# Placement of the post-norm gain multiply for the last accumulator block, between the shared accumulator tail and the final store

A Trainium2 kernel in Tile, reviewed for correctness before it was run.

## The reference

~~~python
import math
import jax, jax.numpy as jnp
from jax import lax
import numpy as np
D_MODEL = 2048
BATCH = 1
SEQ = 256
DEPTH = 2
CHUNK = 64
Q_BLOCK = 128
N_MIXERS = 2
N_ATTN = (DEPTH + 1) // 2
N_RWKV = DEPTH // 2
DA_HEADS = 8
DA_HEAD_DIM = D_MODEL // DA_HEADS // 2
DA_V_DIM = 2 * DA_HEAD_DIM
ROT_DIM = DA_HEAD_DIM // 4
ROPE_THETA = 500000.0
DA_SUBLN_EPS = 1e-5
RW_HEAD = 64
RW_HEADS = D_MODEL // RW_HEAD
LORA_DECAY = 96
LORA_A = 96
LORA_GATE = 256
GN_EPS = 64e-5
FFN = 4 * D_MODEL
EPS = 1e-6
NEG_INF = -1e30
kernel_name = "hybrid_diffattn_rwkv7_sqrelu_stream"
def rms_norm(x, g, eps=EPS):
    xf = x.astype(jnp.float32)
    y = xf * lax.rsqrt(jnp.mean(xf * xf, axis=-1, keepdims=True) + eps)
    return (y * g.astype(jnp.float32)).astype(x.dtype)
def rope_partial(x, pos):
    half = ROT_DIM // 2
    inv_freq = ROPE_THETA ** (-jnp.arange(half, dtype=jnp.float32) * (2.0 / ROT_DIM))
    ang = pos[:, None] * inv_freq[None, :]
    cos = jnp.cos(ang)[None, :, None, :].astype(x.dtype)
    sin = jnp.sin(ang)[None, :, None, :].astype(x.dtype)
    x1 = x[..., :half]
    x2 = x[..., half:ROT_DIM]
    xp = x[..., ROT_DIM:]
    return jnp.concatenate([x1 * cos - x2 * sin, x2 * cos + x1 * sin, xp], axis=-1)
def diff_attention(h, wq, wk, wv, wo, lam_vecs, subln_g, lambda_init):
    B, S, _ = h.shape
    q = (h @ wq).reshape(B, S, 2 * DA_HEADS, DA_HEAD_DIM)
    k = (h @ wk).reshape(B, S, 2 * DA_HEADS, DA_HEAD_DIM)
    v = (h @ wv).reshape(B, S, DA_HEADS, DA_V_DIM)
    pos = jnp.arange(S, dtype=jnp.float32)
    q = rope_partial(q, pos) * (DA_HEAD_DIM ** -0.5)
    k = rope_partial(k, pos)
    lv = lam_vecs.astype(jnp.float32)
    lam = jnp.exp(jnp.sum(lv[0] * lv[1])) - jnp.exp(jnp.sum(lv[2] * lv[3])) + lambda_init
    outs = []
    for qb in range(S // Q_BLOCK):
        q0 = qb * Q_BLOCK
        k_end = q0 + Q_BLOCK
        s = jnp.einsum('bqhd,bkhd->bhqk', q[:, q0:k_end], k[:, :k_end]).astype(jnp.float32)
        q_chunk = (q0 + jnp.arange(Q_BLOCK)) // CHUNK
        k_chunk = jnp.arange(k_end) // CHUNK
        allowed = k_chunk[None, :] <= q_chunk[:, None]
        s = jnp.where(allowed[None, None], s, NEG_INF)
        p = jax.nn.softmax(s, axis=-1).reshape(B, DA_HEADS, 2, Q_BLOCK, k_end)
        pd = (p[:, :, 0] - lam * p[:, :, 1]).astype(v.dtype)
        outs.append(jnp.einsum('bhqk,bkhe->bqhe', pd, v[:, :k_end]))
    o = jnp.concatenate(outs, axis=1)
    o = rms_norm(o, subln_g, DA_SUBLN_EPS) * (1.0 - lambda_init)
    return o.reshape(B, S, DA_HEADS * DA_V_DIM) @ wo
def rwkv7_time_mix(h, mix, wr, wk, wv, wo, w0, w1, w2, a0, a1, a2, g1, g2,
                   k_k, k_a, r_k, lnx_g, lnx_b):
    B, S, D = h.shape
    f32 = jnp.float32
    xx = jnp.pad(h, ((0, 0), (1, 0), (0, 0)))[:, :-1] - h
    xr = h + xx * mix[0]
    xw = h + xx * mix[1]
    xk = h + xx * mix[2]
    xv = h + xx * mix[3]
    xa = h + xx * mix[4]
    xg = h + xx * mix[5]
    r = xr @ wr
    w = -jax.nn.softplus(-(w0 + jnp.tanh(xw @ w1) @ w2)) - 0.5
    k = xk @ wk
    v = xv @ wv
    a = jax.nn.sigmoid(a0 + (xa @ a1) @ a2)
    g = jax.nn.sigmoid(xg @ g1) @ g2
    def heads(t):
        return t.reshape(B, S, RW_HEADS, RW_HEAD).astype(f32)
    kk = heads(k * k_k)
    kk = kk / jnp.maximum(jnp.sqrt(jnp.sum(kk * kk, axis=-1, keepdims=True)), 1e-12)
    k = k * (1.0 + (a - 1.0) * k_a)
    r_h, k_h, v_h, a_h = heads(r), heads(k), heads(v), heads(a)
    decay = jnp.exp(-jnp.exp(heads(w)))
    def step(state, inp):
        rt, wt, kt, vt, kkt, at = inp
        sa = jnp.einsum('bhvk,bhk->bhv', state, -kkt)
        state = (state * wt[:, :, None, :]
                 + sa[..., None] * (kkt * at)[:, :, None, :]
                 + vt[..., None] * kt[:, :, None, :])
        yt = jnp.einsum('bhvk,bhk->bhv', state, rt)
        return state, yt
    xs = tuple(jnp.moveaxis(t, 1, 0) for t in (r_h, decay, k_h, v_h, kk, a_h))
    state0 = jnp.zeros((B, RW_HEADS, RW_HEAD, RW_HEAD), f32)
    _, y = lax.scan(step, state0, xs)
    y = jnp.moveaxis(y, 0, 1)
    mu = jnp.mean(y, axis=-1, keepdims=True)
    var = jnp.mean(jnp.square(y - mu), axis=-1, keepdims=True)
    y = ((y - mu) * lax.rsqrt(var + GN_EPS)).reshape(B, S, D)
    y = y * lnx_g.astype(f32) + lnx_b.astype(f32)
    bonus = jnp.sum(r_h * k_h * r_k.astype(f32), axis=-1, keepdims=True) * v_h
    out = (y + bonus.reshape(B, S, D)).astype(h.dtype) * g
    return out @ wo
def sqrelu_mlp(h, w1, w2):
    u = jax.nn.relu(h @ w1)
    return (u * u) @ w2
def setup_inputs(seed: int = 0) -> dict:
    key = jax.random.key(seed)
    ks = iter(jax.random.split(key, 48))
    f32 = jnp.float32
    def nrm(shape, scale):
        return jax.random.normal(next(ks), shape, f32) * scale
    def gain(shape):
        return 1.0 + 0.02 * jax.random.normal(next(ks), shape, f32)
    D = D_MODEL
    sd = D ** -0.5
    return {
        "x": nrm((BATCH, SEQ, D), 1.0),
        "g_pre_mix": gain((DEPTH, D)),
        "g_post_mix": gain((DEPTH, D)),
        "g_pre_ffn": gain((DEPTH, D)),
        "g_post_ffn": gain((DEPTH, D)),
        "ffn_w1": nrm((DEPTH, D, FFN), sd),
        "ffn_w2": nrm((DEPTH, FFN, D), FFN ** -0.5),
        "da_wq": nrm((N_ATTN, D, 2 * DA_HEADS * DA_HEAD_DIM), sd),
        "da_wk": nrm((N_ATTN, D, 2 * DA_HEADS * DA_HEAD_DIM), sd),
        "da_wv": nrm((N_ATTN, D, DA_HEADS * DA_V_DIM), sd),
        "da_wo": nrm((N_ATTN, DA_HEADS * DA_V_DIM, D), sd),
        "da_lambda": nrm((N_ATTN, 4, DA_HEAD_DIM), 0.1),
        "da_subln": gain((N_ATTN, DA_V_DIM)),
        "rw_mix": jax.random.uniform(next(ks), (N_RWKV, 6, D), f32),
        "rw_wr": nrm((N_RWKV, D, D), sd),
        "rw_wk": nrm((N_RWKV, D, D), sd),
        "rw_wv": nrm((N_RWKV, D, D), sd),
        "rw_wo": nrm((N_RWKV, D, D), sd),
        "rw_w0": jax.random.uniform(next(ks), (N_RWKV, D), f32, -6.0, -1.0),
        "rw_w1": nrm((N_RWKV, D, LORA_DECAY), sd),
        "rw_w2": nrm((N_RWKV, LORA_DECAY, D), 0.1 * LORA_DECAY ** -0.5),
        "rw_a0": nrm((N_RWKV, D), 0.1),
        "rw_a1": nrm((N_RWKV, D, LORA_A), sd),
        "rw_a2": nrm((N_RWKV, LORA_A, D), 0.1 * LORA_A ** -0.5),
        "rw_g1": nrm((N_RWKV, D, LORA_GATE), sd),
        "rw_g2": nrm((N_RWKV, LORA_GATE, D), LORA_GATE ** -0.5),
        "rw_kk": 0.85 + 0.05 * jax.random.normal(next(ks), (N_RWKV, D), f32),
        "rw_ka": gain((N_RWKV, D)),
        "rw_rk": nrm((N_RWKV, RW_HEADS, RW_HEAD), 0.1),
        "rw_lnx_g": gain((N_RWKV, D)),
        "rw_lnx_b": nrm((N_RWKV, D), 0.01),
    }
def reference(x, g_pre_mix, g_post_mix, g_pre_ffn, g_post_ffn, ffn_w1, ffn_w2,
              da_wq, da_wk, da_wv, da_wo, da_lambda, da_subln,
              rw_mix, rw_wr, rw_wk, rw_wv, rw_wo, rw_w0, rw_w1, rw_w2,
              rw_a0, rw_a1, rw_a2, rw_g1, rw_g2, rw_kk, rw_ka, rw_rk,
              rw_lnx_g, rw_lnx_b):
    for i in range(DEPTH):
        j = i // N_MIXERS
        hn = rms_norm(x, g_pre_mix[i])
        if i % N_MIXERS == 0:
            lambda_init = 0.8 - 0.6 * math.exp(-0.3 * i)
            m = diff_attention(hn, da_wq[j], da_wk[j], da_wv[j], da_wo[j],
                               da_lambda[j], da_subln[j], lambda_init)
        else:
            m = rwkv7_time_mix(hn, rw_mix[j], rw_wr[j], rw_wk[j], rw_wv[j], rw_wo[j],
                               rw_w0[j], rw_w1[j], rw_w2[j], rw_a0[j], rw_a1[j], rw_a2[j],
                               rw_g1[j], rw_g2[j], rw_kk[j], rw_ka[j], rw_rk[j],
                               rw_lnx_g[j], rw_lnx_b[j])
        x = x + rms_norm(m, g_post_mix[i])
        hn = rms_norm(x, g_pre_ffn[i])
        x = x + rms_norm(sqrelu_mlp(hn, ffn_w1[i], ffn_w2[i]), g_post_ffn[i])
    return x
_drawn_inputs = setup_inputs
def setup_inputs(seed=0):
    import zlib
    import numpy as np
    out = dict(_drawn_inputs(seed))
    spreads = {}
    factors = {'g_pre_ffn': 2.836,
     'g_post_ffn': 3.187,
     'da_subln': 8.956,
     'rw_w1': 8.0,
     'rw_w2': 8.0,
     'rw_lnx_g': 45.592,
     'rw_lnx_b': 64.0,
     'g_post_mix': 2.849,
     'rw_a0': 3.927,
     'rw_a1': 4.36,
     'rw_a2': 4.276,
     'rw_ka': 2.841,
     'rw_rk': 3.976}
    for name, (base, spread) in spreads.items():
        noise = np.random.default_rng([zlib.crc32(name.encode()), seed]).standard_normal(out[name].shape)
        drawn = base * np.exp(spread * noise) if base else spread * noise
        out[name] = __import__('jax').numpy.asarray(drawn.astype(out[name].dtype))
    for name, factor in factors.items():
        out[name] = (out[name] * factor).astype(out[name].dtype)
    return out
~~~

## The kernel before

This version passed the check below.

Parts that the change does not touch are left out, as marked.

~~~python
import math
from contextlib import ExitStack, contextmanager
import numpy as np
import concourse.bass as bass
import concourse.tile as tile
from concourse import mybir
from concourse._compat import with_exitstack
F32 = mybir.dt.float32
F32R = mybir.dt.float32r
I32 = mybir.dt.int32
AF = mybir.ActivationFunctionType
ALU = mybir.AluOpType
AX = mybir.AxisListType
PSUM = bass.MemoryType.PSUM
D = 2048
S = 256
P = 128
KT = D // P
FFN = 4 * D
EPS = 1e-6
SUBLN_EPS = 1e-5
GN_EPS = 64e-5
HD = 128
ROT = 32
RAW = 4
DECAY_C = math.exp(-0.5)
VECS = ["gm0", "gm1", "gf0", "gf1", "mix0", "mix1", "mix2", "mix3", "mix4", "mix5", "w0", "a0", "kk", "ka", "rk", "lng", "lnb"]
class Kern:
    def __init__(self, ctx, tc, a, upto):
# ... lines 30 to 32 left out
        self.cp = ctx.enter_context(tc.tile_pool(name="const", bufs=1))
        self.wp = ctx.enter_context(tc.tile_pool(name="wts", bufs=1))
        self.sm = ctx.enter_context(tc.tile_pool(name="small", bufs=1))
        top = ctx.enter_context(tc.tile_pool(name="top", bufs=1, side="right"))
        self.top = top.tile([P, 120], F32, name="top")
        self.pp = None
        vec = self.cp.tile([P, len(VECS), KT], F32, name="vec")
        nc.scalar.dma_start(vec, a["vec"])
        self.vec = {n: vec[:, i, :] for i, n in enumerate(VECS)}
        self.ident = self.cp.tile([P, P], F32, name="ident")
        nc.gpsimd.dma_start(self.ident, a["c_id"])
        self.ones = self.cp.tile([P, P], F32, name="ones")
        nc.gpsimd.memset(self.ones, 1.0)
        V_ = self.vec
        half = self.cp.tile([P, 5, KT], F32, name="halfv")
# ... lines 48 to 58 left out
    def banks(self, ctx, name, **roles):
        self.pp = ctx.enter_context(self.tc.tile_pool(name=name, bufs=1, space=PSUM))
        self.roles = roles
    def ps(self, role):
        return self.pp.tile([P, 512], F32, name="ps_" + role, tag=role, bufs=self.roles[role])
    def shifted(self, pool, name, o=448):
        t = pool.tile([P, 1024 + 128], F32R, name=name)
        return t[:, o // 4:o // 4 + 1024].rearrange("p (k t) -> p k t", k=4)
    def small(self, n, name):
        return self.sm.tile([P, n], F32, name=name, tag="sm", bufs=48)
# ... lines 69 to 83 left out
    def pair(self):
        return tuple(self.wp.tile([P, 1024], F32R, name="w" + y, tag="w" + y, bufs=4) for y in ("hi", "lo"))
    def parts(self, hi, lo, src, x, eng=None):
        self.nc.scalar.copy(hi[:, x], src[:, x])
        (eng or self.nc.vector).tensor_tensor(lo[:, x], src[:, x], hi[:, x].bitcast(F32), op=ALU.subtract)
    def raw(self, dram):
        out = []
        for x in range(0, dram.shape[-1], 1024):
            w = min(1024, dram.shape[-1] - x)
            raw = self.wp.tile([P, 1024], F32, name="raw", tag="raw", bufs=RAW)[:, :w]
# ... lines 94 to 125 left out
    def row(self, pool, dram, tag="row", bufs=1, width=D):
        r = pool.tile([P, width], F32, name=tag, tag=tag, bufs=bufs)
        self.nc.sync.dma_start(r, dram.partition_broadcast(P))
        return r
    def gains(self, pool, dram):
        def load(c, queue=self.nc.gpsimd):
            g = pool.tile([P, 512], F32, name="gpost", tag="gpost", bufs=2)
            queue.dma_start(g, dram[c * 512:c * 512 + 512].partition_broadcast(P))
            return g
        self.gain = {c: load(c, self.nc.sync) for c in range(2)}
        self.load_gain = load
    def beside(self, gen, delay=0):
# ... lines 138 to 174 left out
        return e
    def mm_b(self, ps, XH, XL, unit, kt0, first, last):
        for m in range(2):
            for half in range(2):
                e = self.mm_bh(ps, XH, XL, unit[half], kt0 // 4 + half, m, first and half == 0, last and half == 1)
                self.tick()
        return e
    def kick(self):
        if not self.due:
            return []
        self.due = False
        with self.behind(self.done):
            return [self.nc.tensor.matmul(self.ps("d")[:, :8], lhsT=self.ident, rhs=self.ident[:, :8], start=True, stop=True)]
    def mm_bh(self, ps, XH, XL, half, c, m, first, last, ks=range(4)):
        nc = self.nc
        wh, wl = (w.rearrange("p (k c) -> p k c", k=4) for w in half)
        cl = slice(m * P, (m + 1) * P)
        for k in ks:
            xh, xl = XH[c][:, k, :], XL[c][:, k, :]
            with self.behind(*self.kick()):
                nc.tensor.matmul(ps[m], lhsT=wh[:, k, cl], rhs=xh, start=first and k == 0, stop=False)
            nc.tensor.matmul(ps[m], lhsT=wh[:, k, cl], rhs=xl, start=False, stop=False)
            e = nc.tensor.matmul(ps[m], lhsT=wl[:, k, cl], rhs=xh, start=False, stop=last and k == 3)
        return e
    def proj_b(self, w, XH, XL, evac, panels=range(8), roles=("mm",), kicks=()):
        for pn in panels:
            self.due = pn in kicks
            ps = [self.ps(roles[pn % len(roles)])[:, :S] for _ in range(2)]
            for u in range(2):
                self.done = self.mm_b(ps, XH, XL, self.unit(w[pn, u]), 8 * u, u == 0, u == 1)
            for m in range(2):
                evac(pn * 2 + m, ps[m])
    def open_x(self, ctx, name, side):
        self.xp = ctx.enter_context(self.tc.tile_pool(name=name, bufs=1, side=side))
        return [self.xp.tile([P, 2, 512], F32, name=f"{name}{c}") for c in range(4)]
    def open_acc(self, ctx, name):
        ap = ctx.enter_context(self.tc.tile_pool(name=name, bufs=1, side="right"))
        self.acc = [ap.tile([P, 2, 512], F32, name=f"{name}{c}") for c in range(4)]
    def square(self, src, ss, scale=1.0):
        junk = self.xp.tile([P, 512], F32, name="junk", tag="junk")[:, :src.shape[-1]]
        return self.nc.scalar.activation(junk, src, AF.Square, scale=scale, accum_out=ss)
    def rms(self, src, t):
        ss = self.small(4, "ss")
        for c in range(4):
            self.sqi = self.square(src[c][:, t, :], ss[:, c:c + 1])
        return self.rms_scale(ss, 1, D, EPS, "pre", 4)
    def spread(self, rs, tmp, role, bufs=1):
        nc = self.nc
        pb = self.ps(role)[:, :S]
        for t in range(2):
            nc.tensor.transpose(pb[:, t * P:(t + 1) * P], rs[t].to_broadcast([P, P]), self.ident)
        return pb
    def gained(self, hi, lo, src, g):
        return (self.nc.scalar.activation(hi, src, AF.Copy, scale=g),
                self.nc.vector.scalar_tensor_tensor(lo, src, g, hi.bitcast(F32), op0=ALU.mult, op1=ALU.subtract))
    @contextmanager
    def behind(self, *ins):
        with ExitStack() as ctx:
            for i in ins:
                ctx.enter_context(self.tc.issue_after(i.ins))
            yield
    def acc_add(self, c, ps, first):
        nc, acc = self.nc, self.acc[c]
        for t in range(2):
            if first:
                nc.scalar.copy(acc[:, t, :], ps[t])
            else:
                nc.vector.tensor_tensor(acc[:, t, :], ps[t], acc[:, t, :], op=ALU.add)
    def acc_last(self, c, ps, xs=None, tmp=None):
        for t in range(2):
            self.acc_tail(c, t, slice(0, 512), ps[t], xs, tmp)
    def acc_tail(self, c, t, x, ps, xs, tmp):
        nc, at = self.nc, self.acc[c][:, t, x]
        if (c, t) == (0, 0):
            self.pss = [self.small(5, "pss") for _ in range(2)]
            self.mom = [[self.small(5, "mom") for _ in range(3)] for _ in range(2)]
            self.got = [0, 0]
            self.tails = [None, None]
        n = self.got[t]
        self.got[t] += 1
        if xs:
            xx, xa, aa = (m[:, n:n + 1] for m in self.mom[t])
            xt = xs[c][:, t, x]
            self.square(xt, xx, D ** -0.5)
        nc.vector.tensor_tensor(at, ps[:, x], at, op=ALU.add)
        self.square(at, self.pss[t][:, n:n + 1])
        if xs or x.start == 0:
            nc.vector.tensor_tensor(at, at, self.gain[c][:, x], op=ALU.mult)
        if t and x.stop == 512 and c < 2:
            self.gain[c + 2] = self.load_gain(c + 2)
        if xs:
            junk = tmp.tile([P, 512], F32, name="junkv", tag="junkv", bufs=1)[:, x]
            e = nc.vector.scalar_tensor_tensor(junk, xt, 2.0 / D, at, op0=ALU.mult, op1=ALU.mult, accum_out=xa)
            self.tails[t] = e, self.square(at, aa, D ** -0.5)
    def rms_ahead(self, t):
        nc, r, n = self.nc, self.post[t], self.got[t]
        xx, xa, aa = (self.small(1, "mom1") for _ in range(3))
        for dst, src in zip((xx, xa, aa), self.mom[t]):
            nc.vector.tensor_reduce(dst, src[:, :n], axis=AX.X, op=ALU.add)
        nc.vector.tensor_scalar_add(xx, xx, EPS)
        v = self.small(1, "pre_v")
        nc.vector.tensor_scalar(v, aa, r, xa, op0=ALU.mult, op1=ALU.add)
        nc.vector.tensor_scalar(v, v, r, xx, op0=ALU.mult, op1=ALU.add)
        nc.vector.tensor_scalar_max(v, v, EPS)
        return self.rsqrt(v, 1, "pre")
    def postnorm(self, xs, after=None, ahead=False):
        nc, acc = self.nc, self.acc
        rs, self.post, self.next = [], [], []
        for t in range(2):
            rs.append(self.rms_scale(self.pss[t][:, :self.got[t]], 1, D, EPS, "post", 4))
            self.post.append(rs[t])
            if ahead:
                with self.behind(self.tails[t][0]):
                    self.next.append(self.rms_ahead(t))
        dg = []
        def part(ps, n, src, right, first, last):
            for t in range(2):
                for k in range(2):
                    x = slice((2 * (n % 2) + k) * P, (2 * (n % 2) + k + 1) * P)
                    nc.tensor.matmul(ps[:, k, t * P:(t + 1) * P], lhsT=src[n // 2][:, t, x], rhs=right[t],
                                     start=first and t + k == 0, stop=last and t + k == 2)
        def turn(n, role):
            ps = self.ps(role).rearrange("p (k t) -> p k t", k=2)
            part(ps, n, xs, [self.ident] * 2, True, False)
            def finish():
                if not dg:
                    for t in range(2):
                        dg.append(self.xp.tile([P, P], F32, name=f"dgp{t}"))
                        self.dgi = nc.vector.tensor_scalar_mul(dg[t], self.ident, rs[t])
                part(ps, n, acc, dg, False, True)
                return ps
            return finish
        def diagonals(t, room):
            both = self.small(1, "both")
            nc.vector.tensor_tensor(both, rs[t], self.next[t], op=ALU.mult)
            dg.append(self.xp.tile([P, P], F32, name=f"dgp{t}"))
            dg.append(room)
            for d, sc in zip(dg[-2:], (self.next[t], both)):
                self.dgi = nc.vector.tensor_scalar_mul(d, self.ident, sc)
        def scaled(ps, n, t):
            for k in range(2):
                x = slice((2 * (n % 2) + k) * P, (2 * (n % 2) + k + 1) * P)
                for y, src in enumerate((xs, acc)):
                    nc.tensor.matmul(ps[:, k, t * P:(t + 1) * P], lhsT=src[n // 2][:, t, x], rhs=dg[2 * t + y],
                                     start=t + k + y == 0, stop=t + k + y == 3)
        def turned(n, role):
            ps = self.ps(role).rearrange("p (k t) -> p k t", k=2)
            for t in range(2):
                for k in range(2):
                    x = slice((2 * (n % 2) + k) * P, (2 * (n % 2) + k + 1) * P)
                    nc.tensor.transpose(ps[:, k, t * P:(t + 1) * P], xs[n // 2][:, t, x], self.ident)
            return ps
        def update(c, t, aside=False):
            if aside:
                nc.scalar.activation(acc[c][:, t, :], acc[c][:, t, :], AF.Copy, scale=rs[t])
                return nc.gpsimd.tensor_tensor(xs[c][:, t, :], acc[c][:, t, :], xs[c][:, t, :], op=ALU.add)
            return nc.vector.scalar_tensor_tensor(xs[c][:, t, :], acc[c][:, t, :], rs[t], xs[c][:, t, :],
                                                  op0=ALU.mult, op1=ALU.add)
        return turn, turned, update, after, (diagonals, scaled)
    def attention(self, xs):
        nc, a, tc = self.nc, self.a, self.tc
        with ExitStack() as ctx:
            ac = ctx.enter_context(tc.tile_pool(name="at_c", bufs=1))
            vp = ctx.enter_context(tc.tile_pool(name="at_v", bufs=1))
            tmp = ctx.enter_context(tc.tile_pool(name="at_t", bufs=2))
            xhl = ctx.enter_context(tc.tile_pool(name="at_x", bufs=1))
            qkv = ctx.enter_context(tc.tile_pool(name="at_q", bufs=10))
            XH, XL = [], []
            xt = [vp.tile([P, 4, S], F32, name="xt", tag="v", bufs=4) for _ in range(4)]
            pb = self.ps("mm")
            ps0 = [pb[:, S * m:S * m + S] for m in range(2)]
            loads = []
            for c in range(4):
                XH.append(self.shifted(xhl, f"xh{c}"))
                XL.append(self.shifted(xhl, f"xl{c}"))
                raw = self.wp.tile([P, 1024], F32, name="raw", tag="raw", bufs=RAW)
# ... lines 351 to 364 left out
            cst = ac.tile([P, 768], F32, name="cst")
            amask, rc, rsn = cst[:, 0:256], cst[:ROT, 256:512], cst[:ROT, 512:768]
            RB = ac.tile([P, S], F32, name="rb")
# ... lines 368 to 374 left out
            def swapped(t):
                sw = tmp.tile([ROT, 4, S], F32, name="sw", tag="sw", bufs=1)
# ... lines 377 to 384 left out
            QK = [[qkv.tile([P, 4, S], F32, name=f"{n}{c}", tag="qk") for n in "qk"] for c in range(4)]
            Q, K = ([x[i] for x in QK] for i in range(2))
# ... lines 387 to 410 left out
            pr = ac.tile([P, 2, 128], F32, name="pr")
# ... lines 412 to 421 left out
            V, OH, OL = [], [], []
            for c in range(4):
# ... lines 424 to 426 left out
                v = vp.tile([P, 2, 512], F32, name="v", tag="v", bufs=4)
# ... lines 428 to 432 left out
                OH.append(qkv.tile([P, 4, S], F32R, name="oh", tag="qk"))
                OL.append(qkv.tile([P, 4, S], F32R, name="ol", tag="qk"))
# ... lines 435 to 437 left out
            self.gains(ctx.enter_context(tc.tile_pool(name="at_g", bufs=1, side="right")), a["gpost"][0])
# ... lines 439 to 447 left out
    def attn_pair(self, j, qb, Q, K, V, OH, OL, amask, rq, nlam, gsub, tmp):
# ... lines 449 to 455 left out
        s = tmp.tile([P, 2, S], F32, name="s", tag="s")[:, :, :ke]
# ... lines 457 to 467 left out
        pd = tmp.tile([P, S], F32, name="pd", tag="pd")[:, :ke]
# ... lines 469 to 474 left out
        pdT = tmp.tile([P, S], F32, name="pdT", tag="pdT")[:, :ke]
# ... lines 476 to 482 left out
        junk = tmp.tile([P, 256], F32, name="junk2", tag="pd2")
# ... lines 484 to 486 left out
        on = tmp.tile([P, 256], F32, name="on", tag="on")
# ... lines 488 to 497 left out
    def ffn(self, i, xs, fin, store=None):
        nc, a, tc = self.nc, self.a, self.tc
        w1, w2 = a["ffn1"][i], a["ffn2"][i]
        with ExitStack() as ctx:
            pool = ctx.enter_context(tc.tile_pool(name=f"ff{i}", bufs=8))
            tmp = ctx.enter_context(tc.tile_pool(name=f"ff{i}_t", bufs=2))
            xhl = ctx.enter_context(tc.tile_pool(name=f"ff{i}_x", bufs=1))
            XH, XL = ([self.shifted(xhl, f"fx{y}{c}") for c in range(4)] for y in "hl")
# ... lines 506 to 535 left out
            RB = xhl.tile([P, S], F32, name="frb")
# ... lines 537 to 539 left out
            if after:
                after()
                self.open_acc(ctx, f"acc{i}")
            for fb in range(4):
                UH, UL = [], []
                def evac(m, ps):
                    m = m % 16
                    if m % 4 == 0:
                        UH.append(pool.tile([P, 4, S], F32R, name="uh", tag="pan"))
                        UL.append(pool.tile([P, 4, S], F32R, name="ul", tag="pan"))
                    r = tmp.tile([P, S], F32, name="r", tag="r", bufs=3)
# ... lines 551 to 559 left out
                if fb == 3:
                    self.gains(ctx.enter_context(tc.tile_pool(name=f"ff{i}_g", bufs=1, side="right")), a["gpostf"][i])
# ... lines 562 to 593 left out
    def rwkv(self, xs, fin, xctx, pctx):
        nc, a, tc = self.nc, self.a, self.tc
        outer = ExitStack()
        pool = outer.enter_context(tc.tile_pool(name="rw", bufs=1))
        self.tri = pool.tile([P, P], F32, name="tri")
        nc.gpsimd.dma_start(self.tri, a["c_rw"][:, 0:P])
        V_ = self.vec
        self.HG = tuple(pool.tile([P, 2, S], F32R, name=f"hg{y}") for y in "hl")
        self.PL = [pool.tile([P, 4, 4], F32, name=f"PL{g}") for g in range(4)]
        self.bon = [pool.tile([P, 2, 8], F32, name=f"bon{g}") for g in range(4)]
        dr = outer.enter_context(tc.tile_pool(name="rwd", bufs=1, space=bass.MemoryType.DRAM))
        xd = [dr.tile([P, 2, 512], F32, name=f"xd{c}") for c in range(4)]
        self.kbd = [dr.tile([P, 4, 4, 64], F32, name=f"kbd{c}") for c in range(8)]
        self.ard = [dr.tile([P, 8, 2, 64], F32, name=f"ard{c}") for c in range(8)]
        self.md = [dr.tile([P, 32, 32], F32, name=f"md{i}") for i in range(2)]
        self.ttd = [dr.tile([P, 32, 32], F32, name=f"ttd{i}") for i in range(2)]
        self.tnd = [dr.tile([64, 32, 32], F32, name=f"tnd{i}") for i in range(2)]
# ... lines 611 to 614 left out
        with ExitStack() as kc:
            rp = kc.enter_context(tc.tile_pool(name="rr", bufs=1))
            cst = rp.tile([P, 880], F32, name="rcst")
# ... lines 618 to 621 left out
            self.HW, self.HA = (tuple(rp.tile([P, 1, S], F32R, name=f"h{x}{y}") for y in "hl") for x in "wa")
            R = [rp.tile([P, 4, S], F32, name=f"r{c}") for c in range(4)]
            mix = kc.enter_context(tc.tile_pool(name="rmix", bufs=8))
            with ExitStack() as ctx:
                lt = ctx.enter_context(tc.tile_pool(name="rp_l", bufs=2))
                xp = ctx.enter_context(tc.tile_pool(name="rp_x", bufs=1))
                pj = ctx.enter_context(tc.tile_pool(name="rp", bufs=1))
                XX = [xp.tile([P, 4, S], F32, name=f"xx{c}") for c in range(4)]
                HN = [pj.tile([P, 4, S + 1], F32, name=f"hnT{c}") for c in range(4)]
                tmp = ctx.enter_context(tc.tile_pool(name="rp_t", bufs=6))
# ... lines 632 to 636 left out
                def mixed(i, c):
                    m = tmp.tile([P, 4, S], F32, name="m", tag="m")
# ... lines 639 to 642 left out
                def pair(mp, tag):
                    return tuple([mp.tile([P, 4, S], F32R, name=f"m{y}", tag=tag, bufs=8) for _ in range(4)] for y in "hl")
                def mixed_split(i, mp, tag, eng=nc.vector):
                    MH, ML = pair(mp, tag)
# ... lines 647 to 649 left out
                def lora(i, w, n, hid):
                    M = [mixed(i, c) for c in range(4)]
# ... lines 652 to 659 left out
                    for m in range(n):
                        t = lt.tile([P, S], F32, name="t", tag="t")
# ... lines 662 to 667 left out
                MH, ML = pair(mix, "mix")
# ... lines 669 to 678 left out
                dgr = lt.tile([P, S], F32, name="dgr", tag="t")
# ... lines 680 to 696 left out
                for c in range(4):
                    m = tmp.tile([P, 4, S], F32, name="m", tag="m")
# ... lines 699 to 752 left out
                xvp = vctx.enter_context(tc.tile_pool(name="rxv", bufs=1, side="right"))
# ... lines 754 to 756 left out
                VH, VL = mixed_split(3, xvp, "xv")
# ... lines 758 to 762 left out
                MH, ML = mixed_split(2, mix, "mix")
            inv = vctx.enter_context(tc.tile_pool(name="rinv", bufs=1, side="right"))
            tmp = kc.enter_context(tc.tile_pool(name="rk_t", bufs=1))
            kcur = [None]
            def ev_k(m, ps):
                g, q = m // 4, (m // 2) % 2
                if m % 2 == 0:
                    kcur[0] = tmp.tile([P, 2, S], F32, name="kr", tag="kr")
# ... lines 771 to 773 left out
            v0 = inv.tile([P, 2, 512], F32, name="v0")
# ... lines 775 to 782 left out
            def load(pn):
                l2 = self.raw(a["l2"][pn // 2, 0][:, 512 * (pn % 2):512 * (pn % 2) + 512])[0]
                un[pn] += [tmp.tile([P, 512], F32R, name=f"l2{y}", tag=f"l2{y}") for y in "hl"]
# ... lines 786 to 809 left out
            V = []
# ... lines 811 to 813 left out
        ld = outer.enter_context(tc.tile_pool(name="rs_l", bufs=1))
        sp = outer.enter_context(tc.tile_pool(name="rs", bufs=1))
        self.mid = None
        pre, OH, OL = {}, {}, {}
        G = {}
        def pres():
            for g in range(4):
                yield from self.after(lambda: g < 1 or ("kbt", g - 1) in done)
                yield from self.after(lambda: g < 2 or ("chain", g - 2) in done)
                pre[g] = yield from self.scan_pre(g, ld, sp)
                done.add(("pre", g))
        def emit(g, t, o):
            if g not in OH:
                OH[g] = self.mid.tile([P, 4, S], F32R, name="roh", tag="oT", bufs=6)
                OL[g] = self.mid.tile([P, 4, S], F32R, name="rol", tag="oT", bufs=6)
# ... lines 829 to 831 left out
        def norm(g, t, *args):
            if t == 0:
                G[g] = []
                def gate():
                    yield from self.after(lambda: g == 0 or ("norm", g - 1, 1) in done)
                    yield from self.gate(g, sp, G[g])
                    done.add(("gate", g))
# ... lines 839 to 843 left out
            else:
                yield from self.after(lambda: g < 3 or ("wo", g - 3) in done)
                emit(g, t, o)
            done.add(("norm", g, t))
# ... lines 848 to 856 left out
        for c in range(1, 4):
            vpanel(c)(sp.tile([P, 2, 512], F32, name="v", tag="v", bufs=3))
        self.wait(lambda: ("inv", 1) in done and ("norm", 0, 1) in done)
        vctx.close()
        self.mid = mid = mctx.enter_context(tc.tile_pool(name="rm", bufs=1, side="right"))
        self.acc = [mid.tile([P, 2, 512], F32, name=f"racc{c}") for c in range(4)]
        for h in held:
            emit(*h)
        def wo(g):
            self.wait(lambda: ("out", g, 0) in done and ("out", g, 1) in done)
            for c in range(4):
                ps = [self.ps("a" if g < 2 or c % 2 else "mm") for _ in range(2)]
                X = [{g: x[g]} for x in (OH, OL)]
                self.mm_a(ps, *X, self.unit(a["rwo"][g, c]), 4 * g, True, True)
# ... lines 871 to 884 left out
        def after():
            mctx.close()
            self.acc = None
        return xs, lambda: self.postnorm(xs, after)
    def decays(self, g, q, tmp, rq, un):
        nc, V_ = self.nc, self.vec
        self.op = {}
        def T2(name, bufs=1):
            self.op[name] = tmp.tile([P, 2, S], F32, name=name, tag=name, bufs=bufs)
# ... lines 894 to 916 left out
        ar = self.op["ar"] = tmp.tile([P, 8, 2, 64], F32, name="ar", tag="AR", bufs=2)
# ... lines 918 to 924 left out
    def scan_operands(self, g, q, tmp, rq, kq):
        nc, V_ = self.nc, self.vec
        def T2(name, bufs=1):
            return tmp.tile([P, 2, S], F32, name=name, tag=name, bufs=bufs)
# ... lines 929 to 936 left out
        kb = tmp.tile([P, 4, 4, 64], F32, name="kb", tag="KB", bufs=2)
# ... lines 938 to 959 left out
        rnx = tmp.tile([P, 512], F32, name="rnx", tag="rnx")
# ... lines 961 to 984 left out
        ms = tmp.tile([P, 8, 64], F32, name="ms", tag="ms")
# ... lines 986 to 992 left out
    def inverse_blocks(self, part, sp):
        nc = self.nc
        eng, queue = [(nc.vector, nc.scalar), (nc.gpsimd, nc.gpsimd)][part]
        MT = sp.tile([P, 32, 32], F32, name="MT", tag="MT")
        queue.dma_start(MT, self.md[part])
        TN = sp.tile([P, 32, 32], F32, name="TN", tag="TN")
# ... lines 999 to 1001 left out
        for j in range(31):
            n, w = 31 - j, j + 1
            pd = sp.tile([P, 256], F32, name="pd", tag="pd", bufs=1)
# ... lines 1005 to 1009 left out
        TT = sp.tile([P, 32, 32], F32, name="TT", tag="MT")
# ... lines 1011 to 1016 left out
    def scan_pre(self, g, ld, sp):
        nc = self.nc
        KB, AR = [], []
        for q in range(2):
            kb = ld.tile([P, 4, 4, 64], F32, name="kb2", tag="KB", bufs=2)
            ar = ld.tile([P, 8, 2, 64], F32, name="ar2", tag="AR", bufs=4)
# ... lines 1023 to 1030 left out
        QT = []
        for pr_ in range(4):
# ... lines 1033 to 1039 left out
            for e in range(2):
                qt = sp.tile([P, 4, 128], F32, name="qt", tag="QT", bufs=16)
# ... lines 1042 to 1050 left out
    def scan_chain(self, g, sp, pre, v, norm, done):
        nc, a = self.nc, self.a
        KB, AR, QT = pre
# ... lines 1054 to 1058 left out
        TP = sp.tile([P, 8, 2, 64], F32, name="TP", tag="TP")
        T1 = sp.tile([P, 8, 2, 32], F32, name="T1", tag="W")
        VU = sp.tile([P, 4, 512], F32, name="VU", tag="VU")
# ... lines 1062 to 1073 left out
        KBT = []
        for pr_ in range(4):
# ... lines 1076 to 1078 left out
            kt_ = sp.tile([P, 3, 128], F32, name="kbt", tag="KBT", bufs=4)
# ... lines 1080 to 1102 left out
        W = sp.tile([P, 512], F32, name="W", tag="W")
        SB = sp.tile([P, 4, 128], F32, name="SB", tag="SB")
        SD = sp.tile([P, 4, 64], F32, name="SD", tag="SD")
# ... lines 1106 to 1162 left out
    def gate(self, g, sp, G):
# ... lines 1164 to 1167 left out
        G.append(sp.tile([P, 4, S], F32, name="G", tag="G"))
# ... lines 1169 to 1180 left out
    def group_norm(self, g, t, sp, yps, v, G, room, live):
# ... lines 1182 to 1185 left out
        nc.vector.tensor_reduce(mu, y8, axis=AX.X, op=ALU.add)
        nc.vector.tensor_scalar_mul(mu, mu, 1.0 / 64)
        YN = sp.tile([P, 512], F32, name="YN", tag="YN")
        BV = sp.tile([P, 512], F32, name="BV", tag="BV")
        yn = YN.rearrange("p (h x) -> p h x", h=8)
        nc.vector.tensor_tensor(yn, y8, mu.unsqueeze(2).to_broadcast(bc), op=ALU.subtract)
        bv = BV.rearrange("p (h x) -> p h x", h=8)
        nc.scalar.activation(bv, yn, AF.Square)
        vs = self.small(8, "vs")
        nc.vector.tensor_reduce(vs, bv, axis=AX.X, op=ALU.add)
        rs = self.rms_scale(vs, 8, 64, GN_EPS, "gn")
        nc.vector.tensor_tensor(yn, yn, rs.unsqueeze(2).to_broadcast(bc), op=ALU.mult)
        nc.vector.tensor_tensor(bv, v[:, t, :].rearrange("p (h x) -> p h x", h=8),
                                self.bon[g][:, t, :].unsqueeze(2).to_broadcast(bc), op=ALU.mult)
        yield 6
        yield from self.after(room)
        live.add((g, t))
        o = sp.tile([P, 4, P], F32, name="o", tag="o", bufs=3)
        pT = self.ps("d")
        for j in range(4):
            nc.tensor.transpose(pT[:, j * P:(j + 1) * P], YN[:, j * P:(j + 1) * P], self.ident)
        for j in range(4):
            kt = 4 * g + j
            nc.scalar.activation(o[:, j, :], pT[:, j * P:(j + 1) * P], AF.Identity,
                                 scale=self.vec["lng"][:, kt:kt + 1], bias=self.vec["lnb"][:, kt:kt + 1])
        yield 0
        pT = self.ps("d")
        for j in range(4):
            nc.tensor.transpose(pT[:, j * P:(j + 1) * P], BV[:, j * P:(j + 1) * P], self.ident)
        nc.vector.tensor_tensor(o, o, pT.rearrange("p (j t) -> p j t", j=4), op=ALU.add)
        nc.gpsimd.tensor_tensor(o, o, G[0][:, :, t * P:(t + 1) * P], op=ALU.mult)
        yield 3
        return o
@with_exitstack
def tile_kernel(ctx, tc, a, out, upto=4):
    nc = tc.nc
    kn = Kern(ctx, tc, a, upto)
    xctx, pctx = ExitStack(), ExitStack()
    xs = kn.open_x(xctx, "x1", "right")
    kn.open_acc(xctx, "acc1")
    kn.banks(pctx, "ps1", mm=3, a=2, b=1, c=1, d=1)
    fin = kn.attention(xs)
    if upto >= 2:
        fin = kn.ffn(0, xs, fin)
    if upto >= 3:
        xs, fin = kn.rwkv(xs, fin, xctx, pctx)
    o = out.rearrange("(t p) (c n) -> c p t n", p=P, n=512)
    def send(c, t, src=None):
        nc.sync.dma_start(o[c][:, t, :], src if src is not None else xs[c][:, t, :])
    def direct(c, t, rs):
        return nc.vector.scalar_tensor_tensor(xs[c][:, t, :], kn.acc[c][:, t, :], rs, xs[c][:, t, :],
                                              op0=ALU.mult, op1=ALU.add)
    def by_sums(role, c, t):
        ps = kn.ps(role)
        with kn.behind(kn.last):
            nc.tensor.matmul(ps, lhsT=kn.ident, rhs=xs[c][:, t, :], start=True, stop=False)
        def finish(dg):
            nc.tensor.matmul(ps, lhsT=dg, rhs=kn.acc[c][:, t, :], start=False, stop=True)
            nc.scalar.copy(xs[c][:, t, :], ps)
        return finish
    scale = []
    def diagonal(t):
        scale.append(kn.rms_scale(kn.pss[t][:, :kn.got[t]], 1, D, EPS, "post", 4))
        dg = kn.xp.tile([P, P], F32, name=f"dgo{t}", tag=f"dgp{t}")
        return dg, nc.vector.tensor_scalar_mul(dg, kn.ident, scale[t])
    dgs = []
    def store(t, stage=0):
        if t == 0 and stage == 0:
            dgs.append(diagonal(0)[0])
            for c in (3, 0):
                e = direct(c, 0, scale[0])
                send(c, 0)
            return e
        elif t == 0:
            direct(1, 0, scale[0])
            send(1, 0)
        else:
            one = by_sums("c", 2, 0)
            one(dgs[0])
            send(2, 0)
            two = [by_sums("bd"[c], c, 1) for c in range(2)]
            dg, _ = diagonal(1)
            e = direct(2, 1, scale[1])
            send(2, 1)
            two[0](dg)
            send(0, 1)
            at = kn.acc[3][:, 1, 256:]
            with kn.behind(e):
                nc.vector.tensor_tensor(at, at, kn.gain[3][:, 256:], op=ALU.mult)
            direct(3, 1, scale[1])
            send(3, 1)
            two[1](dg)
            send(1, 1)
    if upto >= 4:
        kn.ffn(1, xs, fin, store)
        after = None
    else:
        _, _, update, after, _ = fin()
        for t in range(2):
            for c in range(4):
                update(c, t)
                nc.sync.dma_start(o[c][:, t, :], xs[c][:, t, :])
    if after:
        after()
    pctx.close()
    xctx.close()
def _units_a(w):
    k, n = w.shape
    return np.ascontiguousarray(w.reshape(k // 512, 4, P, n // 512, 512).transpose(0, 3, 2, 1, 4)).reshape(
        k // 512, n // 512, P, 2048)
def _units_b(w):
    k, n = w.shape
    return np.ascontiguousarray(w.reshape(k // 1024, 8, P, n // 256, 256).transpose(3, 0, 2, 1, 4)).reshape(
        n // 256, k // 1024, P, 2048)
def _pad(w, rows, cols):
    out = np.zeros((rows, cols), w.dtype)
    out[:w.shape[0], :w.shape[1]] = w
    return out
def _constants():
    f = np.float32
    pos = np.arange(S, dtype=np.float32)
    inv = (500000.0 ** (-np.arange(ROT // 2, dtype=np.float32) * np.float32(2.0 / ROT))).astype(f)
    ang = (inv[:, None] * pos[None, :]).astype(f)
    cos, sin = np.cos(ang).astype(f), np.sin(ang).astype(f)
    at = np.zeros((P, 768), f)
    at[:64, 192:256] = -1e30
    at[:ROT, 256:512] = np.concatenate([cos, cos])
    at[:ROT, 512:768] = np.concatenate([-sin, sin])
    s = np.arange(P)[:, None] % 64
    t = np.arange(64)[None, :]
    rw = np.zeros((P, 904), f)
    rw[:, 0:64] = s < t
    rw[:, 64:128] = s <= t
    rw[:, 128:640] = (np.arange(512) % 64 != 0)[None, :]
    for i in range(2):
        for h in range(4):
            rw[:, 640 + 4 * i + h] = (2 * i + np.arange(P) // 64) == h
            rw[h, 648 + P * i:648 + P * (i + 1)] = (2 * i + np.arange(P) // 64) == h
    return np.eye(P, dtype=f), at, rw
def _layout(x, g_pre_mix, g_post_mix, g_pre_ffn, g_post_ffn, ffn_w1, ffn_w2, da_wq, da_wk, da_wv, da_wo,
            da_lambda, da_subln, rw_mix, rw_wr, rw_wk, rw_wv, rw_wo, rw_w0, rw_w1, rw_w2, rw_a0, rw_a1, rw_a2,
            rw_g1, rw_g2, rw_kk, rw_ka, rw_rk, rw_lnx_g, rw_lnx_b):
    A = {}
    A["x"] = x[0]
    A["xT"] = x[0].T.reshape(4, 4, P, S).transpose(0, 2, 1, 3)
    A["gpost"], A["gpostf"] = g_post_mix, g_post_ffn
    A["ffn1"] = np.stack([_units_b(w) for w in ffn_w1])
    A["ffn2"] = np.stack([_units_a(w) for w in ffn_w2])
    A["wq"], A["wk"] = _units_b(da_wq[0]), _units_b(da_wk[0])
    A["wv"], A["wo"] = _units_a(da_wv[0]), _units_a(da_wo[0])
    A["lam"], A["subln"] = da_lambda[0].reshape(-1), da_subln[0]
    A["rwr"], A["rwk"] = _units_b(rw_wr[0]), _units_b(rw_wk[0])
    A["rwv"], A["rwo"] = _units_a(rw_wv[0]), _units_a(rw_wo[0])
    A["lg1"] = _units_b(rw_g1[0])[0]
    for n, w in (("lw1", rw_w1[0]), ("la1", rw_a1[0])):
        A[n] = _pad(w, D, P).reshape(KT, P, P).transpose(1, 0, 2).reshape(1, P, 2048)
    wa = np.stack([_pad(rw_w2[0], P, D), _pad(rw_a2[0], P, D)])
    wa = wa.reshape(2, P, 4, 2, 256).transpose(2, 1, 3, 0, 4).reshape(4, P, 1024)
    g2 = rw_g2[0].reshape(2, P, 4, 512).transpose(2, 1, 0, 3).reshape(4, P, 1024)
    A["l2"] = np.stack([wa, g2], axis=1)
    rows = [g_pre_mix[0], g_pre_mix[1], g_pre_ffn[0], g_pre_ffn[1]] + list(rw_mix[0]) + [rw_w0[0], rw_a0[0], rw_kk[0], rw_ka[0], rw_rk[0].reshape(-1), rw_lnx_g[0], rw_lnx_b[0]]
    A["vec"] = np.stack([r.reshape(KT, P).T for r in rows], axis=1)
    A["c_id"], A["c_at"], A["c_rw"] = _constants()
    return {k: np.ascontiguousarray(v) for k, v in A.items()}
def build(A, upto=4):
    import concourse.bacc as bacc
    nc = bacc.Bacc("TRN2", target_bir_lowering=False, num_devices=1)
    aps = {k: nc.dram_tensor(f"in_{k}", v.shape, mybir.dt.from_np(v.dtype), kind="ExternalInput").ap()
           for k, v in A.items()}
    out = nc.dram_tensor("out_0", (S, D), F32, kind="ExternalOutput").ap()
    with tile.TileContext(nc) as tc:
        tile_kernel(tc, aps, out, upto)
    return nc, {f"in_{k}": v for k, v in A.items()}
def kernel(**inputs):
    from concourse.bass_utils import run_bass_kernel_spmd
# ... lines 1361 to 1364 left out
~~~

## The change

The last FFN finishes with block (c, t) = (3, 1), and its vector work sits on the critical path to the last output store. The gain multiply for the first half of that block moves out of `acc_tail` into `store`, where the multiply of the whole block is queued behind the update of block (2, 1). The sum of squares, and so the post-norm scale, becomes available sooner. One 512-wide multiply also replaces two 256-wide ones.

~~~diff
--- before.py
+++ after.py
@@ -257,9 +257,9 @@
             xt = xs[c][:, t, x]
             self.square(xt, xx, D ** -0.5)
         nc.vector.tensor_tensor(at, ps[:, x], at, op=ALU.add)
         self.square(at, self.pss[t][:, n:n + 1])
-        if xs or x.start == 0:
+        if xs or (c, t) != (3, 1):
             nc.vector.tensor_tensor(at, at, self.gain[c][:, x], op=ALU.mult)
         if t and x.stop == 512 and c < 2:
             self.gain[c + 2] = self.load_gain(c + 2)
         if xs:
@@ -1268,11 +1268,11 @@
             e = direct(2, 1, scale[1])
             send(2, 1)
             two[0](dg)
             send(0, 1)
-            at = kn.acc[3][:, 1, 256:]
+            at = kn.acc[3][:, 1, :]
             with kn.behind(e):
-                nc.vector.tensor_tensor(at, at, kn.gain[3][:, 256:], op=ALU.mult)
+                nc.vector.tensor_tensor(at, at, kn.gain[3], op=ALU.mult)
             direct(3, 1, scale[1])
             send(3, 1)
             two[1](dg)
             send(1, 1)
~~~

## The check

The check is the build for the chip, then a run in the instruction-level simulator with its race detector on. The run must end, and the outputs must be finite and agree with the reference within bounds. The ways it can end:

A. it passes
B. a data race: two accesses to the same memory (SBUF, PSUM or DRAM) that nothing orders, a PSUM bank conflict among them
C. a semaphore race: a wait that different increments can meet, or an increment or clear that is not ordered with a wait and can change what the wait sees
D. deadlock or hang: instructions wait on each other for ever, whether the build finds the cycle, the simulator stops, or the run times out
E. NaN or inf turns up in an output or on the way
F. wrong values: finite, but they differ from the reference by more than the check allows
G. a read of memory that was never written or still holds another tile's data, or an access out of bounds
H. the build refuses the kernel: no space, an operand or instruction that the hardware rules do not allow, or a check of the builder such as low-precision accumulation
I. the chip stops the program with an error

## The review, before the run

**Final FFN, block (3,1).** Before, the first half (`x.start == 0`) got its gain in `acc_tail`, and `store` multiplied columns 256 onward. Now neither half gets it in `acc_tail`, and `store` multiplies `kn.acc[3][:, 1, :]` by `kn.gain[3]`. Both are [P, 512], so the shapes agree, and each column is scaled exactly once.

**Order inside the final FFN.** `self.square(at, self.pss[t][:, n:n + 1])` reads `at` before any gain, as the reference's mean of squares needs. The multiply in `store` is traced after the add and the square, and `direct(3, 1, scale[1])` is traced after the multiply. Tile orders all of these from tile accesses. `behind(e)` only adds an edge from an earlier vector instruction, so it forms no cycle.

**Gain slots.** Tag `gpost` has two slots. Blocks 2 and 3 are the last loads, and nothing evicts `gain[3]` afterwards. The old `store` already read this tile at the same point, so its lifetime is unchanged.

**Other blocks of the final FFN.** All other tails must have `x.start == 0`, or the old version would have missed their gain. The new condition is true for them, so they are unchanged. `pss` has five columns, which fits four blocks plus one split.

**PSUM, semaphores, space.** No bank, tile, DMA or semaphore is added. The `by_sums` reads are of blocks (2,0), (0,1) and (1,1), and none touches (3,1).

**Other callers of `acc_tail`.** This is the doubtful place. The helper is shared by every phase, because `postnorm` builds its scale from `self.pss` and `self.got`, and only `acc_tail` fills them. The new test `if xs or (c, t) != (3, 1)` treats "no `xs`" as meaning "final FFN", but `acc_last(self, c, ps, xs=None, tmp=None)` makes no `xs` the default.

`xs` is needed only for the moments in `self.mom`, which `rms_ahead` consumes when `ahead=True`, and for the instructions in `self.tails`. The RWKV phase returns `lambda: self.postnorm(xs, after)`, with `ahead` left False. It has no use for the moments and very probably calls `acc_last(c, ps)`. Attention may do the same, since the `turn` path in `postnorm` serves a consumer that is not ahead.

For such a caller `acc_last` passes `slice(0, 512)`. The old test multiplied block (3,1), because `x.start == 0`. The new one skips it, and nothing restores it: the compensating multiply is in `store`, which is passed only to `kn.ffn(1, xs, fin, store)`. The `turn`, `update` and `part` paths of `postnorm` all assume `acc` already holds the gain.

**Size of the error.** The block is rows 128..255, columns 1536..2047, one eighth of the activations. `g_post_mix` is about 2.849, so the mixer's contribution there would be about 2.85 times too small. The normalised branch has unit scale, so the residual is off by about 1.85 rms. The following pre-norm and FFN then spread it over all columns of those rows. The result is finite but far beyond rounding.

**Could it still pass?** Only if RWKV and attention both hand `xs` to the tail. RWKV would then compute two squares and a product per block for moments nobody reads. The RWKV call is in lines left out, so this stays open, but the visible `postnorm(xs, after)` argues against it.

**NaN, uninitialised reads.** The skipped multiply was in place over data already written, so no read becomes undefined.

The least trustworthy place is the condition `if xs or (c, t) != (3, 1)` as seen from the RWKV output projection.

A 0.19, B 0.02, C 0.01, D 0.01, E 0.01, F 0.74, G 0.01, H 0.01, I 0.00

Forecast: F.

## The result

The version gave wrong values.

~~~text
output 0 (1, 256, 2048): relative error 3.340e-01 (under 2e-2 is asked for); farthest at (0, 173, 1721): 2.0090811252593994 for -12.03612232208252
~~~

## The repair

A later version passed the same check. Against the failing version:

~~~diff
--- before.py
+++ after.py
@@ -252,19 +252,19 @@
             self.tails = [None, None]
         n = self.got[t]
         self.got[t] += 1
         if xs:
             xx, xa, aa = (m[:, n:n + 1] for m in self.mom[t])
             xt = xs[c][:, t, x]
             self.square(xt, xx, D ** -0.5)
         nc.vector.tensor_tensor(at, ps[:, x], at, op=ALU.add)
         self.square(at, self.pss[t][:, n:n + 1])
-        if xs or (c, t) != (3, 1):
+        if xs or (c, t) != (3, 1) or x.stop - x.start == 512:
             nc.vector.tensor_tensor(at, at, self.gain[c][:, x], op=ALU.mult)
         if t and x.stop == 512 and c < 2:
             self.gain[c + 2] = self.load_gain(c + 2)
         if xs:
             junk = tmp.tile([P, 512], F32, name="junkv", tag="junkv", bufs=1)[:, x]
             e = nc.vector.scalar_tensor_tensor(junk, xt, 2.0 / D, at, op0=ALU.mult, op1=ALU.mult, accum_out=xa)
             self.tails[t] = e, self.square(at, aa, D ** -0.5)
     def rms_ahead(self, t):
         nc, r, n = self.nc, self.post[t], self.got[t]
~~~

## Why

`acc_tail` is shared by the phases that end in a post-norm, and it applies the post-norm gain. The change replaced the test `if xs or x.start == 0:` with `if xs or (c, t) != (3, 1):`. A call without `xs` on block (3, 1) now skips the multiply by `self.gain[c][:, x]`, whatever the slice.

Two kinds of call can meet that condition:

- **The final FFN.** The old code shows that its last block came in pieces: the piece from column 0 was scaled in `acc_tail`, and `store` scaled columns 256 onward. The five `pss` columns fit three whole blocks and two halves for `t` = 1. Here the change balances. Both halves are skipped, and `store` multiplies `kn.acc[3][:, 1, :]` by `kn.gain[3]`.
- **A whole-block call.** `acc_last` passes `slice(0, 512)` and defaults to `xs=None`. The old test was true for it because `x.start` is 0, while the new one is false for block (3, 1). Nothing makes up the loss, since the compensating multiply is in `store`, which only `kn.ffn(1, xs, fin, store)` receives.

For such a phase `postnorm` adds `acc` times the scale to the residual with the gain missing on rows 128 to 255, columns 1536 to 2047. The gains are about 2.849 for `g_post_mix` and 3.187 for `g_post_ffn`, so the branch there is about three times too small. The scale itself stays right, because `self.square(at, ...)` precedes the multiply. Later norms and matmuls carry the error on through those rows.

The tool message fits. Row 173 is in `t` = 1 and column 1721 is in `c` = 3, so the farthest element lies in the skipped block. It lies in the first half of that block. The values are finite and simply wrong.

The repair adds `or x.stop - x.start == 512` to the condition. Against the failing version it changes only calls without `xs`, on block (3, 1), of full width. Since that alone turned the failure into a pass, at least one such call exists. A whole-block call is scaled in `acc_tail` again, and the two 256-wide halves of the final FFN are still left to `store`. Every column is scaled exactly once, so the repair cures the fault and does not merely hide it. The rest of that hunk is unchanged context, and the edit in `store` stays as it was and was not at fault.

The evidence does not settle which phase makes the full-width call. RWKV is the likeliest, because it returns `self.postnorm(xs, after)` without `ahead` and so has no use for the moments that `xs` produces. Attention and the first FFN, which gets no `store`, are not excluded; their calls are in lines left out. The figure 3.340e-01 does not decide between one caller and several.

## On a chip

Yes: wrong values from the same missing multiply would come out on a chip, because the Python condition leaves the multiply out of the instruction stream when the kernel is built. This rests on the code; no chip run is shown.

## The review in hindsight

The review was right in letter and cause. The deciding step was to leave the final FFN, where the two edits balance, and ask who else calls `acc_tail`. It set the default `xs=None` and the whole slice of `acc_last` beside `store`, which goes only to `kn.ffn(1, xs, fin, store)`. The absent `ahead` in `postnorm(xs, after)` then made a caller without `xs` likely.

One real flaw: "Only if RWKV and attention both hand `xs` to the tail" leaves out `kn.ffn(0, xs, fin)`. That call ends in a post-norm too and gets no `store`, so a full-width tail without `xs` there would have failed in the same way. The list of callers to clear should have had three entries. The block it named, rows 128 to 255 and columns 1536 to 2047, holds the farthest element of the tool message.

## What to carry to other kernels

When work moves out of a shared helper into one caller, list every caller of the helper and check that the skip condition holds only for the caller that took the work over. An argument left at its default or a block index is a weak stand-in for "this phase", and here at least one other call matched it too. For each caller, count how often every column gets the operation: the answer must be exactly once.
